# A change to a kernel

A Trainium2 kernel in Tile for eight cores. Each change is traced through the code before it is run; then its result is given, and at the end why.

## The inputs

From the reference program:

~~~python
D_MODEL = 1024
BATCH = 1
SEQ = 512
DEPTH = 1
MIX_WIDTH = D_MODEL
HEAD_DIM = 64
ATTN_WIDTH = MIX_WIDTH // 2
N_Q_HEADS = ATTN_WIDTH // HEAD_DIM
N_KV_HEADS = 2
KV_GROUP = N_Q_HEADS // N_KV_HEADS
KV_WIDTH = N_KV_HEADS * HEAD_DIM
WINDOW = 128
ATTN_BLOCK = 128
LRU_WIDTH = MIX_WIDTH - ATTN_WIDTH
LRU_BLOCKS = 8
LRU_BLOCK_W = LRU_WIDTH // LRU_BLOCKS
CONV_WIDTH = 4
LRU_C = 8.0
IN_SPLITS = [ATTN_WIDTH, ATTN_WIDTH + KV_WIDTH, ATTN_WIDTH + 2 * KV_WIDTH, ATTN_WIDTH + 2 * KV_WIDTH + LRU_WIDTH]
IN_COLS = ATTN_WIDTH + 2 * KV_WIDTH + 2 * LRU_WIDTH
N_EXPERTS = 32
TOP_K = 4
D_EXPERT = D_MODEL
SWIGLU_LIMIT = 7.0
SWIGLU_ALPHA = 1.702
MOE_BLOCK = 256
EPS = 1e-6
kernel_name = "hymba_griffin_swa_sink_moe_adaln"
_drawn_inputs = setup_float32
def setup_float32(seed: int = 0) -> dict:
    key = jax.random.key(0)
    ks = jax.random.split(key, 26)
    L, D, E, F = DEPTH, D_MODEL, N_EXPERTS, D_EXPERT
    nrm = lambda k, shape, s: jax.random.normal(k, shape, jnp.float32) * s
    a0 = jax.random.uniform(ks[13], (L, LRU_WIDTH), jnp.float32, minval=0.9, maxval=0.999)
    root = a0 ** (1.0 / LRU_C)
    return {
        "x": nrm(ks[0], (BATCH, SEQ, D), 1.0),
        "c": nrm(ks[1], (BATCH, D), 1.0),
        "w_ada": nrm(ks[2], (L, D, 6 * D), 0.5 * D ** -0.5),
        "b_ada": nrm(ks[3], (L, 6 * D), 0.02),
        "g_mix": 1.0 + nrm(ks[4], (L, D), 0.05),
        "w_in": nrm(ks[5], (L, D, IN_COLS), D ** -0.5),
        "conv_w": nrm(ks[6], (L, CONV_WIDTH, LRU_WIDTH), CONV_WIDTH ** -0.5),
        "conv_b": nrm(ks[7], (L, LRU_WIDTH), 0.02),
        "w_rg_a": nrm(ks[8], (L, LRU_BLOCKS, LRU_BLOCK_W, LRU_BLOCK_W), LRU_BLOCK_W ** -0.5),
        "b_rg_a": nrm(ks[9], (L, LRU_BLOCKS, LRU_BLOCK_W), 0.02),
        "w_rg_x": nrm(ks[10], (L, LRU_BLOCKS, LRU_BLOCK_W, LRU_BLOCK_W), LRU_BLOCK_W ** -0.5),
        "b_rg_x": nrm(ks[11], (L, LRU_BLOCKS, LRU_BLOCK_W), 0.02),
        "lru_lambda": jnp.log(root) - jnp.log1p(-root),
        "sinks": nrm(ks[12], (L, N_Q_HEADS), 0.5),
        "g_attn_out": 1.0 + nrm(ks[14], (L, ATTN_WIDTH), 0.05),
        "g_lru_out": 1.0 + nrm(ks[15], (L, LRU_WIDTH), 0.05),
        "w_out": nrm(ks[16], (L, MIX_WIDTH, D), MIX_WIDTH ** -0.5),
        "g_ffn": 1.0 + nrm(ks[17], (L, D), 0.05),
        "w_router": nrm(ks[18], (L, D, E), D ** -0.5),
        "b_router": nrm(ks[19], (L, E), 0.01),
        "w_gu": nrm(ks[20], (L, E, D, 2 * F), D ** -0.5),
        "b_gu": nrm(ks[21], (L, E, 2 * F), 0.02),
        "w_down": nrm(ks[22], (L, E, F, D), F ** -0.5),
        "b_down": nrm(ks[23], (L, E, D), 0.02),
        "g_final": 1.0 + nrm(ks[24], (D,), 0.05),
    }
def setup_float32(seed=0):
    import zlib
    import numpy as np
    out = dict(_drawn_inputs(seed))
    spreads = {}
    factors = {'b_rg_a': 33.232,
     'b_rg_x': 7.266,
     'sinks': 8.0,
     'b_router': 3.459,
     'b_gu': 8.0,
     'b_down': 8.0}
    for name, (base, spread) in spreads.items():
        noise = np.random.default_rng([zlib.crc32(name.encode()), seed]).standard_normal(out[name].shape)
        drawn = base * np.exp(spread * noise) if base else spread * noise
        out[name] = __import__('jax').numpy.asarray(drawn.astype(out[name].dtype))
    for name, factor in factors.items():
        out[name] = (out[name] * factor).astype(out[name].dtype)
    return out
def setup_inputs():
    return {k: jnp.asarray(v).astype(jnp.bfloat16) for k, v in setup_float32(0).items()}
~~~

## The kernel

This version passes the check below. Parts that the changes do not touch are left out, as marked.

~~~python
import concourse.bass as bass
import concourse.tile as tile
from concourse import dve_ops, mybir
from concourse.masks import make_identity
F32 = mybir.dt.float32
BF = mybir.dt.bfloat16
I32 = mybir.dt.int32
AF = mybir.ActivationFunctionType
OP = mybir.AluOpType
AX = mybir.AxisListType
NEG = -1.0e30
ALL8 = ("core_a", "core_b", "hbm")
GROUPS = [list(range(8))]
def input_shard_spec():
    return {
        "w_ada": (None, None, ALL8),
        "b_ada": (None, ALL8),
        "conv_w": (None, None, ALL8),
        "conv_b": (None, ALL8),
        "w_rg_a": (None, ALL8, None, None),
        "b_rg_a": (None, ALL8, None),
        "w_rg_x": (None, ALL8, None, None),
# ... lines 23 to 29 left out
def kernel(tc, ins, outs):
    nc = tc.nc
    V, S, T, G = nc.vector, nc.scalar, nc.tensor, nc.gpsimd
    out = outs[0]
    ins = {k: a[tuple(slice(None) for _ in a.shape)] for k, a in ins.items()}
    with tc.sbuf_pool(name="keep", bufs=1) as kp, tc.psum_pool(name="ps", bufs=8) as pp, \
            tc.sbuf_pool(name="wts", bufs=1) as wp, tc.sbuf_pool(name="reg", bufs=1) as rp, \
            tc.tile_pool(name="dr", bufs=1, space=bass.MemoryType.DRAM) as dp:
        KB = 1024
        OFF = dict(x=0, xn=8, hT=16, wada=24, win=36, wout=41, ta=0, tx=2, a=4, om=6, hs=8, ge=10, xc=12, lo=13, P=14,
                   PT=16, mT=18, h2f=20, hoT=24, qx=57, kx=58.25, v=59.25, stage=60, r0=61, r1=65, r2=69, xown=73,
                   gffn=75, junk=77, m=79, mn=81,
                   h2=0, act=9, xT=17, P0=25, P1=29, yT=33, y=41, S=49, acc=53, diag=69, g0=73, g1=74, g2=75, s0=76,
                   s1=77, s2=78, u0=79, u1=80, u2=81, part=0, red0=17, red1=19, red2=21, red3=23, gg=9, xg=13, fin0=33, fin1=37, zf=53, xf=57, fo0=25, fo1=26, junkf=27, junkv=83, ioi=65)
        def sb(shape, dt, name):
            if name in OFF:
                return rp.tile(shape, dt, name=name, tag=name, offset=int(OFF[name] * KB))
            return kp.tile(shape, dt, name=name, tag=name)
        def psf(shape=None):
            return pp.tile(shape or [128, 512], F32, name="psf", tag="ps")
        def psb(shape=None):
            return pp.tile(shape or [128, 1024], BF, name="psb", tag="ps")
        ET = mybir.EngineType
        pid = nc.sync.partition_id()
        pidp = nc.gpsimd.partition_id()
        vecA = sb([14, 128], BF, "vecA")
        vecB = sb([82, 128], BF, "vecB")
# ... lines 57 to 63 left out
        V.memset(wrg[:], 0.0)
        nc.scalar.dma_start(out=vecA[0:8, :], in_=ins["c"][0].rearrange("(k f) -> k f", k=8))
        nc.scalar.dma_start(out=vecA[8:14, :], in_=ins["b_ada"][0].rearrange("(k f) -> k f", k=6))
        for h in range(2):
            nc.sync.dma_start(out=wada[:, 4 * h:4 * h + 4, :],
                              in_=ins["w_ada"][0].rearrange("(k p) f -> p k f", p=128)[:, 4 * h:4 * h + 4, :])
        for i in range(4):
            xl = nc.sync.dma_start(out=x[:, i, :], in_=ins["x"][0, i * 128:(i + 1) * 128, :])
        wi = ins["w_in"][0].rearrange("(k p) f -> p k f", p=128)
        kv = pid // 4
        for dst, start in ((0, pid * 64), (64, pid * 64 + 768), (128, kv * 64 + 512), (192, pid * 64 + 1280),
                           (256, kv * 64 + 640)):
            wl = nc.sync.dma_start(out=win[:, :, dst:dst + 64], in_=wi[:, :, bass.ds(start, 64)])
        wout = sb([128, 8, 1024], BF, "wout")
        stream = [xl, wl]
        streamed = []
        def paced(out_, in_):
            d = nc.sync.dma_start(out=out_, in_=in_)
            tc.add_manual_dep(d.ins, stream[max(0, len(stream) - 3)].ins.name,
                              mybir.DependencyInfo(mybir.DependencyClass.Sync, mybir.DependencyReason.DATA), reason="pace")
            stream.append(d)
            streamed.append(d)
        for h in range(2):
            w2 = ins["w_out"][0, 512 * h:512 * h + 512, :].rearrange("(r p) d -> p r d", p=64)
            for c in range(2):
                paced(wout[64 * h:64 * h + 64, 4 * c:4 * c + 4, :], w2[:, 4 * c:4 * c + 4, :])
        WG, WD = [], []
        for e in range(4):
            wg = ins["w_gu"][0, e].rearrange("(k p) (t f) -> p k t f", p=128, t=2)
            wd = ins["w_down"][0, e].rearrange("(k p) f -> p k f", p=128)
            for c in range(4):
                t = wp.tile([128, 8, 2, 256], BF, name="wgu", tag="w", bufs=12)
                for u in range(2):
                    paced(t[:, :, u, :], wg[:, :, u, c * 256:(c + 1) * 256])
                WG.append(t)
            for c in range(2):
                t = wp.tile([128, 8, 512], BF, name="wdn", tag="w", bufs=12)
                for u in range(2):
                    paced(t[:, 4 * u:4 * u + 4, :], wd[:, 4 * u:4 * u + 4, c * 512:(c + 1) * 512])
                WD.append(t)
        def hold(n, after):
            tc.add_manual_dep(streamed[n].ins, after.ins.name,
                              mybir.DependencyInfo(mybir.DependencyClass.Sync, mybir.DependencyReason.DATA), reason="hold")
        idf = sb([128, 128], F32, "idf")
        idb = sb([128, 128], BF, "idb")
        make_identity(nc, idf[:])
        V.tensor_copy(idb[:], idf[:])
        nc.gpsimd.dma_start(out=vecB[0:8, :], in_=ins["g_mix"][0].rearrange("(k f) -> k f", k=8))
        nc.gpsimd.dma_start(out=vecB[8:16, 0:64], in_=ins["g_attn_out"][0].rearrange("(k f) -> k f", k=8))
        nc.gpsimd.dma_start(out=vecB[8:16, 64:128], in_=ins["g_lru_out"][0].rearrange("(k f) -> k f", k=8))
        nc.gpsimd.dma_start(out=vecB[18:82, :], in_=ins["b_gu"][0].rearrange("e (k f) -> (e k) f", k=16))
        sinkrow = sb([1, 1], BF, "sinkrow")
        xown = sb([64, 1024], BF, "xown")
        gffn = sb([64, 1024], BF, "gffn")
        gfin = sb([64, 1024], BF, "gfin")
        wr = sb([128, 8, 32], BF, "wr")
        brow = sb([1, 32], BF, "brow")
        bdown = sb([32, 1024], BF, "bdown")
        ones = sb([128, 128], BF, "ones")
        V.memset(ones[:], 1.0)
        mask = sb([128, 256], BF, "mask")
        G.memset(mask[:], 0.0)
        G.affine_select(out=mask[:, 0:128], in_=mask[:, 0:128], pattern=[[1, 128]], compare_op=OP.is_gt, fill=NEG,
                        base=0, channel_multiplier=-1)
        G.affine_select(out=mask[:, 128:256], in_=mask[:, 128:256], pattern=[[-1, 128]], compare_op=OP.is_ge, fill=NEG,
                        base=0, channel_multiplier=1)
# ... lines 130 to 136 left out
        G.affine_select(out=triu[:], in_=triu[:], pattern=[[1, 128]], compare_op=OP.is_gt, fill=0.0, base=0,
                        channel_multiplier=-1)
        ioi = sb([128, 512], I32, "ioi")
        G.iota(ioi[:], [[1, 512]], base=-256, channel_multiplier=0)
        iob = sb([128, 512], BF, "iob")
        G.tensor_copy(iob[:], ioi[:])
        L = slice(64, 128)
        qx = sb([128, 516], BF, "qx")
        kx = sb([128, 512], BF, "kx")
        v = sb([128, 4, 64], BF, "v")
        qs = sb([128, 1], F32, "qs")
        V.memset(qs[0:64], 0.125)
        V.memset(qs[64:128], 1.0)
        dg = sb([128, 4, 128], BF, "dg")
        V.memset(dg[:], 0.0)
        sel = sb([128, 4, 64], BF, "sel")
        V.memset(sel[:], 0.0)
        sq = sb([128, 16], F32, "sq")
        ib = idb[:].rearrange("p (r q) -> p r q", r=8)
        V.tensor_reduce(sq[:], ib.rearrange("p r q -> p q r"), axis=AX.X, op=OP.add)
        for i in range(4):
            V.tensor_copy(sel[:, i, 16 * i:16 * i + 16], sq[:])
        lg = sb([64, 40], F32, "lg")
        V.memset(lg[:, 32:40], 3.0e38)
        order = tc.manual_schedule(engines={ET.PE, ET.DVE, ET.Activation})
        order.__enter__()
        S.preload_act_table_set("natural_log_exp_and_others")
        def warm(n):
            for _ in range(n):
                pw = psf()
                T.matmul(pw[:], ones[:], iob[:], start=True, stop=True)
        col = sb([128, 104], F32, "col")
        colb = sb([128, 8], BF, "colb")
# ... lines 170 to 172 left out
        V.tensor_copy(col[:, 0:14], pvA[:, 0:14])
        pm = psf()
        for h in range(2):
            for m in range(6):
# ... lines 177 to 179 left out
            if h == 0:
                modh = sb([128, 6], F32, "modh")
                V.tensor_tensor(modh[:], pm[:, 0:6], col[:, 8:14], OP.add)
        modc = sb([128, 6], F32, "modc")
        V.tensor_tensor(modc[:], pm[:, 6:12], modh[:], OP.add)
        pm2 = psf()
        T.transpose(pm2[0:6, 0:128], modc[:], idf[:])
        modr = sb([6, 128], F32, "modr")
        V.tensor_copy(modr[:], pm2[0:6, 0:128])
        modall = sb([48, 128], F32, "modall")
        with tc.collective(replica_groups=GROUPS, shared_outs=[modall[:]], sems=1) as cc:
            (sem,) = cc.sems
            cc.remote_dma_broadcast_einops(modall[:], modr[:], remote_sem=sem, repeat="R p f -> S (R p) f")
            w0 = cc.wait_inc(sem, 16, acquire=[modall[:]])
        hold(0, w0)
        nc.gpsimd.dma_start(out=lruv[0:4, 64:128], in_=ins["conv_w"][0])
        nc.gpsimd.dma_start(out=lruv[4:5, 64:128], in_=ins["conv_b"])
        nc.gpsimd.dma_start(out=lruv[5:6, 64:128], in_=ins["b_rg_a"][0])
        nc.gpsimd.dma_start(out=lruv[6:7, 64:128], in_=ins["b_rg_x"][0])
        nc.gpsimd.dma_start(out=lruv[7:8, 64:128], in_=ins["lru_lambda"])
        nc.gpsimd.dma_start(out=wrg[64:128, 0, 64:128], in_=ins["w_rg_a"][0, 0])
        nc.gpsimd.dma_start(out=wrg[64:128, 1, 64:128], in_=ins["w_rg_x"][0, 0])
        nc.gpsimd.dma_start(out=sinkrow[:], in_=ins["sinks"])
        moddr = dp.tile([48, 128], F32, name="moddr")
        nc.gpsimd.dma_start(out=moddr[:], in_=modall[:])
        rows = [sb([64, 1024], F32, "r%d" % n) for n in range(4)]
        mdf = moddr[:].rearrange("a b -> (a b)").rearrange("(o f) -> o f", o=1)
        for n, j in enumerate((16, 24, 32, 40)):
            nc.gpsimd.dma_start(out=rows[n][:], in_=mdf[:, j * 128:j * 128 + 1024].broadcast_to([64, 1024]))
        nc.gpsimd.dma_start(out=gffn[:], in_=ins["g_ffn"].broadcast_to([64, 1024]))
        xr4 = ins["x"][0].rearrange("(i r q) d -> r i q d", i=4, r=8)
        for i in range(4):
            nc.gpsimd.dma_start(out=xown[16 * i:16 * i + 16, :],
                                in_=xr4[bass.ds(pidp, 1), i].rearrange("r q d -> (r q) d"))
        nc.gpsimd.dma_start(out=wr[:], in_=ins["w_router"][0].rearrange("(k p) f -> p k f", p=128))
        nc.gpsimd.dma_start(out=brow[:], in_=ins["b_router"])
        nc.gpsimd.dma_start(out=gfin[:], in_=ins["g_final"].rearrange("(o f) -> o f", o=1).broadcast_to([64, 1024]))
        nc.gpsimd.dma_start(out=bdown[:], in_=ins["b_down"][0])
        gt1, B2, A2, gt2 = (rows[n][:] for n in range(4))
        def rstd(dst, ssq, n, p, tmp):
            S.activation(tmp, ssq, AF.Ln, scale=1.0 / n, bias=epsm[0:p, 0:1])
            S.activation(dst, tmp, AF.Exp, scale=-0.5)
        junk = sb([128, 1024], BF, "junk")
        junkv = sb([128, 1024], BF, "junkv")
        ss1 = sb([128, 4], F32, "ss1")
        ln1 = sb([128, 4], F32, "ln1")
        rs1 = sb([128, 4], F32, "rs1")
        xn = sb([128, 4, 1024], BF, "xn")
        pb = [psb([128, 2, 512]) for _ in range(4)]
        def sumsq(i):
            if i % 2 == 0:
                S.activation(junk[:], x[:, i, :], AF.Square, accum_out=ss1[:, i:i + 1])
            else:
                V.scalar_tensor_tensor(junkv[:], x[:, i, :], 1.0, x[:, i, :], OP.mult, OP.mult, accum_out=ss1[:, i:i + 1])
        def norm(i):
            rstd(rs1[:, i:i + 1], ss1[:, i:i + 1], 1024, 128, ln1[:, i:i + 1])
            V.tensor_scalar(xn[:, i, :], x[:, i, :], rs1[:, i:i + 1], None, OP.mult)
            for k in range(8):
                T.transpose(pb[k // 2][:, k % 2, i * 128:(i + 1) * 128], xn[:, i, k * 128:(k + 1) * 128], idb[:])
        sumsq(0)
        sumsq(1)
        norm(0)
        sumsq(2)
        norm(1)
        sumsq(3)
        norm(2)
        norm(3)
        pvB = psb()
        T.transpose(pvB[:, 0:82], vecB[:], idb[0:82, 0:82])
        V.tensor_copy(col[:, 14:96], pvB[:, 0:82])
        bup1 = sb([128, 64], F32, "bup1")
        G.tensor_scalar(bup1[:], col[:, 32:96], 1.0, None, OP.add)
        warm(6)
        pm3 = psf()
        T.transpose(pm3[:, 0:48], modall[:], idf[0:48, 0:48])
        A1 = sb([128, 8], F32, "A1")
        B1 = sb([128, 8], F32, "B1")
        V.scalar_tensor_tensor(A1[:], pm3[:, 8:16], 1.0, col[:, 14:22], OP.add, OP.mult)
        V.tensor_copy(B1[:], pm3[:, 0:8])
        hT = sb([128, 8, 512], BF, "hT")
        for k in range(8):
            ph = pb[k // 2][:, k % 2, :]
            if k in (1, 3, 6):
                S.activation(hT[:, k, :], ph, AF.Identity, scale=A1[:, k:k + 1], bias=B1[:, k:k + 1])
            else:
                V.tensor_scalar(hT[:, k, :], ph, A1[:, k:k + 1], B1[:, k:k + 1], OP.mult, OP.add)
        pvL = psb()
        T.transpose(pvL[:, 0:8], lruv[:], idb[0:8, 0:8])
# ... lines 268 to 274 left out
        V.tensor_scalar(lc[L, 6:7], col[L, 103:104], 0.0, None, OP.min)
        S.activation(lc[L, 4:5], lc[L, 3:4], AF.Exp, scale=-1.0)
        S.activation(lc[L, 5:6], lc[L, 4:5], AF.Ln, bias=1.0)
        V.tensor_tensor(lc[L, 6:7], lc[L, 6:7], lc[L, 5:6], OP.subtract)
# ... lines 279 to 327 left out
        P = sb([128, 4, 256], BF, "P")
        PT = sb([128, 8, 128], BF, "PT")
# ... lines 330 to 335 left out
        S.activation(ta[L], pga[L], AF.Tanh, scale=0.5, bias=lc[L, 0:1])
        S.activation(tx[L], pgx[L], AF.Tanh, scale=0.5, bias=lc[L, 1:2])
        S.activation(ge[L], pk[L], AF.Gelu_apprx_tanh)
        S.preload_act_table_set("natural_log_exp_and_others")
        S.activation(a[L], ta[L], AF.Exp, scale=lc[L, 7:8], bias=lc[L, 7:8])
# ... lines 341 to 346 left out
        S.activation(om[L], om[L], AF.Exp, scale=0.5, bias=epsm[L, 1:2])
# ... lines 348 to 350 left out
        S.activation(es[:], nmx[:], AF.Exp, bias=sink[:])
        V.scalar_tensor_tensor(tx[L], tx[L], 1.0, xc[L], OP.add, OP.mult)
        V.tensor_copy(v[:], pvv[:, 0:256].rearrange("p (i c) -> p i c", i=4))
        V.tensor_tensor(tx[L], tx[L], om[L], OP.mult)
        V.tensor_tensor_scan(hs[L], a[L], tx[L], 0.0, OP.mult, OP.add)
        pt = psb()
        for n in range(4):
            for h in range(2):
                if n or h:
                    T.transpose(pt[:, (2 * n + h) * 128:(2 * n + h) * 128 + 128], P[:, n, h * 128:h * 128 + 128], idb[:])
        S.activation(PT[:, 1:8, :], pt[:, 128:1024].rearrange("p (n k) -> p n k", n=7), AF.Copy)
        po = psf()
        for n in range(4):
            if n:
                T.matmul(po[:, n * 64:n * 64 + 64], PT[:, 2 * n, :], v[:, n - 1, :], start=True, stop=False)
            T.matmul(po[:, n * 64:n * 64 + 64], PT[:, 2 * n + 1, :], v[:, n, :], start=n == 0, stop=True)
        V.tensor_tensor(lo[L], hs[L], ge[L], OP.mult)
        V.tensor_tensor(den[:], den[:], es[:], OP.add)
        V.reciprocal(den[:], den[:])
        plt = psb()
        for n in range(4):
            T.transpose(plt[:, n * 128:n * 128 + 128], lo[:, n * 128:n * 128 + 128], idb[:])
        V.tensor_tensor(stage[:, :, 0:64], po[:, 0:256].rearrange("p (i c) -> p i c", i=4),
                        den[:].unsqueeze(2).broadcast_to([128, 4, 64]), OP.mult)
        S.activation(stage[:, :, 64:128], plt[:, 0:512].rearrange("p (n c) -> p n c", n=4)[:, :, 64:128], AF.Copy)
        m = sb([64, 8, 128], BF, "m")
        with tc.collective(replica_groups=GROUPS, shared_outs=[m[:]], sems=1) as cc:
            (sem,) = cc.sems
            cc.remote_dma_broadcast_einops(m[:], stage[:], remote_sem=sem, rearrange="R (S q) i c -> S (i q) R c")
            w1 = cc.wait_inc(sem, 16, acquire=[m[:]])
        hold(12, w1)
        V.scalar_tensor_tensor(A2, A2, 1.0, gffn[:], OP.add, OP.mult)
        warm(9)
        ss2 = sb([64, 2], F32, "ss2")
        ln2 = sb([64, 2], F32, "ln2")
        rs2 = sb([64, 2], F32, "rs2")
        S.activation(junk[0:64, 0:512].rearrange("p (r c) -> p r c", r=8), m[:, :, 0:64], AF.Square, accum_out=ss2[:, 0:1])
        V.scalar_tensor_tensor(junkv[0:64, 0:512].rearrange("p (r c) -> p r c", r=8), m[:, :, 64:128], 1.0, m[:, :, 64:128],
                               OP.mult, OP.mult, accum_out=ss2[:, 1:2])
        rstd(rs2[:], ss2[:], 512, 64, ln2[:])
        mn = sb([64, 8, 128], BF, "mn")
        V.tensor_scalar(mn[:, :, 0:64], m[:, :, 0:64], rs2[:, 0:1], None, OP.mult)
        V.tensor_scalar(mn[:, :, 64:128], m[:, :, 64:128], rs2[:, 1:2], None, OP.mult)
        pmt = psb([128, 8, 64])
        for r in range(8):
            T.transpose(pmt[:, r, :], mn[:, r, :], idb[0:64, 0:64])
        mT = sb([128, 8, 64], BF, "mT")
        V.tensor_tensor(mT[:], pmt[:], col[:, 22:30].unsqueeze(2).broadcast_to([128, 8, 64]), OP.mult)
        x2 = sb([64, 1024], F32, "x2")
        xa = sb([64, 1024], F32, "h2f")
        ss3 = sb([64, 3], F32, "ss3")
        HS = [slice(0, 512), slice(512, 1024)]
        CH = [slice(0, 512), slice(512, 768), slice(768, 1024)]
        for h in range(3):
            px = psf()
            w = CH[h].stop - CH[h].start
            for r in range(8):
                T.matmul(px[0:64, 0:w], mT[:, r, :], wout[:, r, CH[h]], start=r == 0, stop=r == 7)
            V.tensor_tensor(x2[:, CH[h]], px[0:64, 0:w], gt1[:, CH[h]], OP.mult)
            V.tensor_tensor(x2[:, CH[h]], x2[:, CH[h]], xown[:, CH[h]], OP.add)
            S.activation(junk[0:64, CH[h]], x2[:, CH[h]], AF.Square, accum_out=ss3[:, h:h + 1])
            V.tensor_tensor(xa[:, CH[h]], x2[:, CH[h]], A2[:, CH[h]], OP.mult)
        st = sb([64, 1], F32, "st")
        V.reduce_sum(st[:], ss3[:], axis=AX.X)
        ln3 = sb([64, 1], F32, "ln3")
        rs3 = sb([64, 1], F32, "rs3")
        rstd(rs3[:], st[:], 1024, 64, ln3[:])
        st2 = sb([64, 1024], BF, "st2")
        gat = sb([64, 32], BF, "gat")
# ... lines 420 to 423 left out
        for h in range(2):
            V.scalar_tensor_tensor(st2[:, HS[h]], xa[:, HS[h]], rs3[:], B2[:, HS[h]], OP.mult, OP.add)
            for k in range(4 * h, 4 * h + 4):
                T.transpose(pht[:, k, :], st2[:, k * 128:(k + 1) * 128], idb[0:64, 0:64])
            if h:
                V.tensor_copy(hoT[:, 4:8], pht[:, 4:8])
            else:
                S.activation(hoT[:, 0:4], pht[:, 0:4], AF.Copy)
        yT = sb([128, 8, 512], BF, "yT")
        St = sb([128, 4, 512], BF, "S")
# ... lines 434 to 437 left out
        G.memset(St[:], 0.0)
        plg = psf()
        T.matmul(plg[0:64, 0:32], ones[0:1, 0:64], brow[:], start=True, stop=False)
        for k in range(8):
            T.matmul(plg[0:64, 0:32], hoT[:, k, :], wr[:, k, :], start=False, stop=k == 7)
        V.tensor_copy(lg[:, 0:32], plg[0:64, 0:32])
        t8 = sb([64, 8], F32, "t8")
# ... lines 445 to 455 left out
        sg = sb([64, 1], F32, "sg")
        V.scalar_tensor_tensor(ex[:], ex[:], 1.0, msk[:], OP.mult, OP.mult, accum_out=sg[:])
        V.reciprocal(sg[:], sg[:])
        V.tensor_scalar(gat[:], ex[:], sg[:], None, OP.mult)
        pgt = psb()
        T.transpose(pgt[0:32, 0:64], gat[:], idb[0:64, 0:64])
        gT = sb([32, 64], BF, "gT")
        V.tensor_copy(gT[:], pgt[0:32, 0:64])
        with tc.collective(replica_groups=GROUPS, shared_outs=[h2[:], gr[:]], sems=2) as cc:
            sem, sem2 = cc.sems
            cc.remote_dma_broadcast_einops(h2[:], st2[:], remote_sem=sem, repeat="R (i q) c -> S (R q) i c",
                                           sizes={"i": 4, "q": 16})
            cc.remote_dma_broadcast_einops(gr[:], gT[:], remote_sem=sem2, rearrange="R (S e) c -> S e R c")
            cc.wait_inc(sem2, 16, acquire=[gr[:]])
            w2 = cc.wait_inc(sem, 16, acquire=[h2[:]])
        hold(18, w2)
        grp = sb([4, 4, 8, 16], BF, "grp")
        V.tensor_copy(grp[:], gr[:].rearrange("e r (i q) -> e i r q", i=4))
        pgl = psb()
        for i in range(4):
            T.transpose(pgl[:, 4 * i:4 * i + 4], grp[:, i].rearrange("e r q -> e (r q)"), idb[0:4, 0:4])
        mk = sb([128, 4, 4], BF, "mk")
# ... lines 478 to 483 left out
        y = sb([128, 4, 1024], BF, "y")
        pps = psf()
        for i in range(4):
            T.matmul(pps[:, 4 * i:4 * i + 4], triu[:], mk[:, i, :], start=True, stop=i == 0)
            for k in range(i):
                T.matmul(pps[:, 4 * i:4 * i + 4], ones[:], mk[:, k, :], start=False, stop=k == i - 1)
        for i in range(4):
            T.matmul(pps[:, 16:20], ones[:], mk[:, i, :], start=i == 0, stop=i == 3)
        pos = sb([128, 4, 4], F32, "pos")
        V.scalar_tensor_tensor(pos[:], mk[:], -2000.0, pps[:, 0:16].rearrange("p (i e) -> p i e", i=4), OP.mult, OP.add)
        V.tensor_scalar(pos[:], pos[:], 1744.0, None, OP.add)
        cnti = sb([128, 4, 8], I32, "cnti")
        flag = sb([128, 3, 4], F32, "flag")
# ... lines 497 to 516 left out
        lastpart = []
        def widths(e):
            for key, eng, et in (("t", T, ET.PE), ("v", V, ET.DVE), ("s", S, ET.Activation)):
                _, vals = nc.values_load_multi_w_load_instructions(
                    cnti[0:1, e, :], engines=(et,), min_val=1, max_val=512,
                    skip_runtime_bounds_check_because="DVE clamps them")
                rs = [eng.shape_register(8 * e + k) for k in range(8)]
                eng.move_shape(rs[0:4], [[(1, v)] for v in vals[0:4]])
                eng.move_shape(rs[4:8], [[(1, v)] for v in vals[4:8]])
                regs[key, e] = rs
        def dyn(ap, key, e, k):
            return ap.shape_from_register(regs[key, e][k])
        def evac(e, n, out_, in_, k=0):
            if n % 2:
                S.activation(dyn(out_, "s", e, k), dyn(in_, "s", e, k), AF.Copy)
            else:
                V.tensor_copy(dyn(out_, "v", e, k), dyn(in_, "v", e, k))
        def onehot(e):
            for i in range(4):
                V.tensor_scalar(dyn(Ps[e % 2][:, i, :], "v", e, 1), dyn(iob[:], "v", e, 1), pos[:, i, e:e + 1], None,
                                OP.is_equal)
        def gather(e):
            for k in range(8):
                pg = psf()
                for i in range(4):
                    T.matmul(dyn(pg[:], "t", e, 0), h2[:, i, k * 128:(k + 1) * 128], dyn(Ps[e % 2][:, i, :], "t", e, 0),
                             start=i == 0, stop=i == 3)
                evac(e, k, xT[:, k, :], pg[:])
        def up(e, f):
            w = WG[e * 4 + f // 2]
            o = (f % 2) * 128
# ... lines 548 to 558 left out
            return e, f, s_, u
        def up_post(e, f, s_, u):
            uv = dyn(u[:], "v", e, 0)
            V.tensor_scalar(uv, uv, 8.0, -6.0, OP.min, OP.max)
            V.custom_op(dve_ops.TENSOR_TENSOR_REDUCE, out=dyn(act[:, f, :], "v", e, 0), in0=uv, in1=dyn(s_[:], "v", e, 0), s1=1.0)
        def down(e, d):
            py = psf()
            w = WD[e * 2 + d // 4]
            for f in range(8):
                T.matmul(dyn(py[:], "t", e, 0), w[:, f, (d % 4) * 128:(d % 4) * 128 + 128], dyn(act[:, f, :], "t", e, 0),
                         start=f == 0, stop=f == 7)
            evac(e, d, yT[:, d, :], py[:])
        def select(e):
            for j in range(4):
                pS = psf()
                for i in range(4):
                    o, m_ = pS[:, i * 128:i * 128 + 128], diag[:, e * 4 + i, :]
                    if j:
                        o, m_ = dyn(o, "t", e, 1 + j), dyn(m_, "t", e, 1 + j)
                    T.matmul(o, Ps[e % 2][:, i, j * 128:j * 128 + 128], m_, start=True, stop=True)
                if j == 0:
                    S.activation(St[:, 0, :], pS[:], AF.Copy)
                else:
                    evac(e, j, St[:, j, :], pS[:], 4 + j)
        def rows_of(e, j):
            for h in range(2):
                pt_ = psf()
# ... lines 586 to 598 left out
                else:
                    V.tensor_scalar(dyn(yo, "v", e, 4 + j), dyn(pt_[:], "v", e, 4 + j), flag[:, j - 1, e:e + 1], None, OP.mult)
        def scatter(e, i):
            for h in range(2):
                pa = psf()
# ... lines 604 to 615 left out
        if True:
            gather(0)
            widths(0)
            for e in range(4):
                late = None
                for f in range(8):
# ... lines 622 to 624 left out
                    late = now
                    if e and f == 0:
                        for j in range(4):
                            rows_of(e - 1, j)
                    if e and 2 <= f < 6:
                        scatter(e - 1, f - 2)
                    if e < 3 and f == 6:
                        widths(e + 1)
                        onehot(e + 1)
# ... lines 634 to 637 left out
                for d in range(8):
                    down(e, d)
            lastpart.append(sb([128, 4, 1024], BF, "part"))
            part = lastpart[0]
            for j in range(4):
                rows_of(3, j)
            red = [sb([128, 1024], BF, "red%d" % i) for i in range(4)]
            got = []
            with tc.collective(replica_groups=GROUPS, shared_outs=[r[:] for r in red], sems=4) as cc:
                for i in range(4):
                    scatter(3, i)
                    cc.remote_dma_broadcast_einops(red[i][:], part[:, i, :], remote_sem=cc.sems[i],
                                                   rearrange="R (S q) c -> S (R q) c")
                for i in range(4):
                    cc.wait_inc(cc.sems[i], 16, acquire=[red[i][:]])
        S.preload_act_table_set("natural_log_exp_and_others")
        gg = sb([64, 1024], F32, "gg")
        xg = sb([64, 1024], F32, "xg")
        G.tensor_tensor(gg[:], gt2, gfin[:], OP.mult)
        G.tensor_tensor(xg[:], x2[:], gfin[:], OP.mult)
        xf = sb([64, 1024], F32, "xf")
        zf = sb([64, 1024], F32, "zf")
        ss4 = sb([64, 3], F32, "ss4")
        pr = [psf(), psf()]
        for h in range(2):
            T.matmul(pr[h][0:64, :], gT[:], bdown[:, HS[h]], start=True, stop=False)
        for i in range(4):
            for h in range(2):
                T.matmul(pr[h][0:64, :], sel[:, i, :], red[i][:, HS[h]], start=False, stop=i == 3)
        jf = sb([64, 1024], BF, "junkf")
        for h in range(2):
            V.tensor_tensor(xf[:, HS[h]], pr[h][0:64, :], gt2[:, HS[h]], OP.mult)
            V.tensor_tensor(xf[:, HS[h]], xf[:, HS[h]], x2[:, HS[h]], OP.add)
            S.activation(jf[:, HS[h]], xf[:, HS[h]], AF.Square, accum_out=ss4[:, h:h + 1])
        for h in range(2):
            V.tensor_tensor(zf[:, HS[h]], pr[h][0:64, :], gg[:, HS[h]], OP.mult)
            if h == 0:
                V.tensor_tensor(zf[:, HS[h]], zf[:, HS[h]], xg[:, HS[h]], OP.add)
                V.tensor_tensor(ss4[:, 2:3], ss4[:, 0:1], ss4[:, 1:2], OP.add)
            else:
                V.tensor_tensor(zf[:, HS[h]], zf[:, HS[h]], xg[:, HS[h]], OP.add)
        ln4 = sb([64, 1], F32, "ln4")
        rs4 = sb([64, 1], F32, "rs4")
        rstd(rs4[:], ss4[:, 2:3], 1024, 64, ln4[:])
        fo = [sb([64, 512], BF, "fo%d" % h) for h in range(2)]
        fin = [sb([128, 4, 512], BF, "fin%d" % h) for h in range(2)]
        V.tensor_scalar(fo[0][:], zf[:, HS[0]], rs4[:], None, OP.mult)
        S.activation(fo[1][:], zf[:, HS[1]], AF.Copy, scale=rs4[:])
        order.__exit__(None, None, None)
        ov = out[0].rearrange("(i p) d -> p i d", p=128)
        with tc.collective(replica_groups=GROUPS, shared_outs=[f[:] for f in fin], sems=2) as cc:
            for h in range(2):
                cc.remote_dma_broadcast_einops(fin[h][:], fo[h][:], remote_sem=cc.sems[h], repeat="R (i q) c -> S (R q) i c",
                                               sizes={"i": 4, "q": 16})
            for h in range(2):
                cc.wait_inc(cc.sems[h], 16, acquire=[fin[h][:]])
                nc.sync.dma_start(out=ov[:, :, HS[h]], in_=fin[h][:])
~~~

## The check

Each version is built for the chip and then run in the instruction-level simulator with its race detector on. The run must end, and the outputs must be finite and agree with the reference within bounds. A version can fail by a data race, a semaphore race, a deadlock, NaN or inf, wrong values, a read of memory that it has not written, or a refusal by the build. The simulator fills memory that was never written with NaN and refuses most reads of bytes that still belong to an earlier tile. Tile gives a tile its slot at its first write; tiles of one tag take their slots in the order in which the code first writes them, while other ready work may be reordered; a deadlock over slots is found when the kernel is built.

## Change 1, to the kernel above

~~~diff
--- before.py
+++ after.py
@@ -40,7 +40,7 @@
                    PT=16, mT=18, h2f=20, hoT=24, qx=57, kx=58.25, v=59.25, stage=60, r0=61, r1=65, r2=69, xown=73,
                    gffn=75, junk=77, m=79, mn=81,
                    h2=0, act=9, xT=17, P0=25, P1=29, yT=33, y=41, S=49, acc=53, diag=69, g0=73, g1=74, g2=75, s0=76,
-                   s1=77, s2=78, u0=79, u1=80, u2=81, part=0, red0=17, red1=19, red2=21, red3=23, gg=9, xg=13, fin0=33, fin1=37, zf=53, xf=57, fo0=25, fo1=26, junkf=27, junkv=83, ioi=65)
+                   s1=77, s2=78, u0=79, u1=80, u2=81, part=0, red0=17, red1=19, red2=21, red3=23, gg=9, xg=13, fin0=33, fin1=37, zf=53, xf=57, fo=25, junkf=27, junkv=20, junkw=26, ioi=65)
         def sb(shape, dt, name):
             if name in OFF:
                 return rp.tile(shape, dt, name=name, tag=name, offset=int(OFF[name] * KB))
@@ -71,9 +71,11 @@
             xl = nc.sync.dma_start(out=x[:, i, :], in_=ins["x"][0, i * 128:(i + 1) * 128, :])
         wi = ins["w_in"][0].rearrange("(k p) f -> p k f", p=128)
         kv = pid // 4
+        wls = []
         for dst, start in ((0, pid * 64), (64, pid * 64 + 768), (128, kv * 64 + 512), (192, pid * 64 + 1280),
                            (256, kv * 64 + 640)):
             wl = nc.sync.dma_start(out=win[:, :, dst:dst + 64], in_=wi[:, :, bass.ds(start, 64)])
+            wls.append(wl)
         wout = sb([128, 8, 1024], BF, "wout")
         stream = [xl, wl]
         streamed = []
@@ -101,9 +103,10 @@
                 for u in range(2):
                     paced(t[:, 4 * u:4 * u + 4, :], wd[:, 4 * u:4 * u + 4, c * 512:(c + 1) * 512])
                 WD.append(t)
-        def hold(n, after):
-            tc.add_manual_dep(streamed[n].ins, after.ins.name,
-                              mybir.DependencyInfo(mybir.DependencyClass.Sync, mybir.DependencyReason.DATA), reason="hold")
+        def hold(held, after):
+            for d in held:
+                tc.add_manual_dep(d.ins, after.ins.name,
+                                  mybir.DependencyInfo(mybir.DependencyClass.Sync, mybir.DependencyReason.DATA), reason="hold")
         idf = sb([128, 128], F32, "idf")
         idb = sb([128, 128], BF, "idb")
         make_identity(nc, idf[:])
@@ -115,7 +118,7 @@
         sinkrow = sb([1, 1], BF, "sinkrow")
         xown = sb([64, 1024], BF, "xown")
         gffn = sb([64, 1024], BF, "gffn")
-        gfin = sb([64, 1024], BF, "gfin")
+        gfin = sb([128, 512], BF, "gfin")
         wr = sb([128, 8, 32], BF, "wr")
         brow = sb([1, 32], BF, "brow")
         bdown = sb([32, 1024], BF, "bdown")
@@ -149,13 +152,18 @@
         V.memset(qs[64:128], 1.0)
         dg = sb([128, 4, 128], BF, "dg")
         V.memset(dg[:], 0.0)
-        sel = sb([128, 4, 64], BF, "sel")
-        V.memset(sel[:], 0.0)
+        sel = sb([128, 4, 2, 128], BF, "sel")
+        G.memset(sel[:], 0.0)
         sq = sb([128, 16], F32, "sq")
         ib = idb[:].rearrange("p (r q) -> p r q", r=8)
         V.tensor_reduce(sq[:], ib.rearrange("p r q -> p q r"), axis=AX.X, op=OP.add)
         for i in range(4):
-            V.tensor_copy(sel[:, i, 16 * i:16 * i + 16], sq[:])
+            for h in range(2):
+                V.tensor_copy(sel[:, i, h, 64 * h + 16 * i:64 * h + 16 * i + 16], sq[:])
+        fold = sb([128, 128], F32, "fold")
+        for h in range(2):
+            V.tensor_copy(fold[:, 64 * h:64 * h + 64], idf[:, 0:64])
+            V.tensor_tensor(fold[:, 64 * h:64 * h + 64], fold[:, 64 * h:64 * h + 64], idf[:, 64:128], OP.add)
         lg = sb([64, 40], F32, "lg")
         V.memset(lg[:, 32:40], 3.0e38)
         order = tc.manual_schedule(engines={ET.PE, ET.DVE, ET.Activation})
@@ -191,7 +199,7 @@
             (sem,) = cc.sems
             cc.remote_dma_broadcast_einops(modall[:], modr[:], remote_sem=sem, repeat="R p f -> S (R p) f")
             w0 = cc.wait_inc(sem, 16, acquire=[modall[:]])
-        hold(0, w0)
+        hold(wls[2:] + streamed[0:3], w0)
         nc.gpsimd.dma_start(out=lruv[0:4, 64:128], in_=ins["conv_w"][0])
         nc.gpsimd.dma_start(out=lruv[4:5, 64:128], in_=ins["conv_b"])
         nc.gpsimd.dma_start(out=lruv[5:6, 64:128], in_=ins["b_rg_a"][0])
@@ -202,10 +210,14 @@
         nc.gpsimd.dma_start(out=sinkrow[:], in_=ins["sinks"])
         moddr = dp.tile([48, 128], F32, name="moddr")
         nc.gpsimd.dma_start(out=moddr[:], in_=modall[:])
-        rows = [sb([64, 1024], F32, "r%d" % n) for n in range(4)]
+        rows = [sb([64, 1024], F32, "r%d" % n) for n in range(3)]
+        gt2 = sb([128, 512], F32, "gt2")
         mdf = moddr[:].rearrange("a b -> (a b)").rearrange("(o f) -> o f", o=1)
-        for n, j in enumerate((16, 24, 32, 40)):
+        for n, j in enumerate((16, 24, 32)):
             nc.gpsimd.dma_start(out=rows[n][:], in_=mdf[:, j * 128:j * 128 + 1024].broadcast_to([64, 1024]))
+        for h in range(2):
+            nc.gpsimd.dma_start(out=gt2[64 * h:64 * h + 64, :],
+                                in_=mdf[:, 5120 + 512 * h:5632 + 512 * h].broadcast_to([64, 512]))
         nc.gpsimd.dma_start(out=gffn[:], in_=ins["g_ffn"].broadcast_to([64, 1024]))
         xr4 = ins["x"][0].rearrange("(i r q) d -> r i q d", i=4, r=8)
         for i in range(4):
@@ -213,9 +225,11 @@
                                 in_=xr4[bass.ds(pidp, 1), i].rearrange("r q d -> (r q) d"))
         nc.gpsimd.dma_start(out=wr[:], in_=ins["w_router"][0].rearrange("(k p) f -> p k f", p=128))
         nc.gpsimd.dma_start(out=brow[:], in_=ins["b_router"])
-        nc.gpsimd.dma_start(out=gfin[:], in_=ins["g_final"].rearrange("(o f) -> o f", o=1).broadcast_to([64, 1024]))
+        for h in range(2):
+            nc.gpsimd.dma_start(out=gfin[64 * h:64 * h + 64, :],
+                                in_=ins["g_final"].rearrange("(o f) -> o f", o=1)[:, 512 * h:512 * h + 512].broadcast_to([64, 512]))
         nc.gpsimd.dma_start(out=bdown[:], in_=ins["b_down"][0])
-        gt1, B2, A2, gt2 = (rows[n][:] for n in range(4))
+        gt1, B2, A2 = (rows[n][:] for n in range(3))
         def rstd(dst, ssq, n, p, tmp):
             S.activation(tmp, ssq, AF.Ln, scale=1.0 / n, bias=epsm[0:p, 0:1])
             S.activation(dst, tmp, AF.Exp, scale=-0.5)
@@ -227,29 +241,27 @@
         xn = sb([128, 4, 1024], BF, "xn")
         pb = [psb([128, 2, 512]) for _ in range(4)]
         def sumsq(i):
-            if i % 2 == 0:
+            if i != 2:
                 S.activation(junk[:], x[:, i, :], AF.Square, accum_out=ss1[:, i:i + 1])
             else:
                 V.scalar_tensor_tensor(junkv[:], x[:, i, :], 1.0, x[:, i, :], OP.mult, OP.mult, accum_out=ss1[:, i:i + 1])
         def norm(i):
-            rstd(rs1[:, i:i + 1], ss1[:, i:i + 1], 1024, 128, ln1[:, i:i + 1])
             V.tensor_scalar(xn[:, i, :], x[:, i, :], rs1[:, i:i + 1], None, OP.mult)
             for k in range(8):
                 T.transpose(pb[k // 2][:, k % 2, i * 128:(i + 1) * 128], xn[:, i, k * 128:(k + 1) * 128], idb[:])
         sumsq(0)
         sumsq(1)
-        norm(0)
         sumsq(2)
-        norm(1)
+        rstd(rs1[:, 0:2], ss1[:, 0:2], 1024, 128, ln1[:, 0:2])
         sumsq(3)
-        norm(2)
-        norm(3)
+        rstd(rs1[:, 2:4], ss1[:, 2:4], 1024, 128, ln1[:, 2:4])
+        for i in range(4):
+            norm(i)
         pvB = psb()
         T.transpose(pvB[:, 0:82], vecB[:], idb[0:82, 0:82])
         V.tensor_copy(col[:, 14:96], pvB[:, 0:82])
         bup1 = sb([128, 64], F32, "bup1")
         G.tensor_scalar(bup1[:], col[:, 32:96], 1.0, None, OP.add)
-        warm(6)
         pm3 = psf()
         T.transpose(pm3[:, 0:48], modall[:], idf[0:48, 0:48])
         A1 = sb([128, 8], F32, "A1")
@@ -378,14 +390,14 @@
             (sem,) = cc.sems
             cc.remote_dma_broadcast_einops(m[:], stage[:], remote_sem=sem, rearrange="R (S q) i c -> S (i q) R c")
             w1 = cc.wait_inc(sem, 16, acquire=[m[:]])
-        hold(12, w1)
+        hold(streamed[12:15], w1)
         V.scalar_tensor_tensor(A2, A2, 1.0, gffn[:], OP.add, OP.mult)
         warm(9)
         ss2 = sb([64, 2], F32, "ss2")
         ln2 = sb([64, 2], F32, "ln2")
         rs2 = sb([64, 2], F32, "rs2")
         S.activation(junk[0:64, 0:512].rearrange("p (r c) -> p r c", r=8), m[:, :, 0:64], AF.Square, accum_out=ss2[:, 0:1])
-        V.scalar_tensor_tensor(junkv[0:64, 0:512].rearrange("p (r c) -> p r c", r=8), m[:, :, 64:128], 1.0, m[:, :, 64:128],
+        V.scalar_tensor_tensor(sb([64, 512], BF, "junkw")[:, :].rearrange("p (r c) -> p r c", r=8), m[:, :, 64:128], 1.0, m[:, :, 64:128],
                                OP.mult, OP.mult, accum_out=ss2[:, 1:2])
         rstd(rs2[:], ss2[:], 512, 64, ln2[:])
         mn = sb([64, 8, 128], BF, "mn")
@@ -410,6 +422,9 @@
             V.tensor_tensor(x2[:, CH[h]], x2[:, CH[h]], xown[:, CH[h]], OP.add)
             S.activation(junk[0:64, CH[h]], x2[:, CH[h]], AF.Square, accum_out=ss3[:, h:h + 1])
             V.tensor_tensor(xa[:, CH[h]], x2[:, CH[h]], A2[:, CH[h]], OP.mult)
+        x2p = sb([128, 512], F32, "x2p")
+        for h in range(2):
+            nc.gpsimd.dma_start(out=x2p[64 * h:64 * h + 64, :], in_=x2[:, HS[h]])
         st = sb([64, 1], F32, "st")
         V.reduce_sum(st[:], ss3[:], axis=AX.X)
         ln3 = sb([64, 1], F32, "ln3")
@@ -461,6 +476,10 @@
         T.transpose(pgt[0:32, 0:64], gat[:], idb[0:64, 0:64])
         gT = sb([32, 64], BF, "gT")
         V.tensor_copy(gT[:], pgt[0:32, 0:64])
+        gTp = sb([32, 2, 128], BF, "gTp")
+        G.memset(gTp[:], 0.0)
+        for h in range(2):
+            G.tensor_copy(gTp[:, h, 64 * h:64 * h + 64], gT[:])
         with tc.collective(replica_groups=GROUPS, shared_outs=[h2[:], gr[:]], sems=2) as cc:
             sem, sem2 = cc.sems
             cc.remote_dma_broadcast_einops(h2[:], st2[:], remote_sem=sem, repeat="R (i q) c -> S (R q) i c",
@@ -468,7 +487,7 @@
             cc.remote_dma_broadcast_einops(gr[:], gT[:], remote_sem=sem2, rearrange="R (S e) c -> S e R c")
             cc.wait_inc(sem2, 16, acquire=[gr[:]])
             w2 = cc.wait_inc(sem, 16, acquire=[h2[:]])
-        hold(18, w2)
+        hold(streamed[18:21], w2)
         grp = sb([4, 4, 8, 16], BF, "grp")
         V.tensor_copy(grp[:], gr[:].rearrange("e r (i q) -> e i r q", i=4))
         pgl = psb()
@@ -651,44 +670,39 @@
                 for i in range(4):
                     cc.wait_inc(cc.sems[i], 16, acquire=[red[i][:]])
         S.preload_act_table_set("natural_log_exp_and_others")
-        gg = sb([64, 1024], F32, "gg")
-        xg = sb([64, 1024], F32, "xg")
-        G.tensor_tensor(gg[:], gt2, gfin[:], OP.mult)
-        G.tensor_tensor(xg[:], x2[:], gfin[:], OP.mult)
-        xf = sb([64, 1024], F32, "xf")
-        zf = sb([64, 1024], F32, "zf")
-        ss4 = sb([64, 3], F32, "ss4")
-        pr = [psf(), psf()]
-        for h in range(2):
-            T.matmul(pr[h][0:64, :], gT[:], bdown[:, HS[h]], start=True, stop=False)
+        gg = sb([128, 512], F32, "gg")
+        xg = sb([128, 512], F32, "xg")
+        G.tensor_tensor(gg[:], gt2[:], gfin[:], OP.mult)
+        G.tensor_tensor(xg[:], x2p[:], gfin[:], OP.mult)
+        xf = sb([128, 512], F32, "xf")
+        zf = sb([128, 512], F32, "zf")
+        ss4 = sb([128, 1], F32, "ss4")
+        pr = psf()
+        for h in range(2):
+            T.matmul(pr[:], gTp[:, h, :], bdown[:, HS[h]], start=h == 0, stop=False)
         for i in range(4):
             for h in range(2):
-                T.matmul(pr[h][0:64, :], sel[:, i, :], red[i][:, HS[h]], start=False, stop=i == 3)
-        jf = sb([64, 1024], BF, "junkf")
-        for h in range(2):
-            V.tensor_tensor(xf[:, HS[h]], pr[h][0:64, :], gt2[:, HS[h]], OP.mult)
-            V.tensor_tensor(xf[:, HS[h]], xf[:, HS[h]], x2[:, HS[h]], OP.add)
-            S.activation(jf[:, HS[h]], xf[:, HS[h]], AF.Square, accum_out=ss4[:, h:h + 1])
-        for h in range(2):
-            V.tensor_tensor(zf[:, HS[h]], pr[h][0:64, :], gg[:, HS[h]], OP.mult)
-            if h == 0:
-                V.tensor_tensor(zf[:, HS[h]], zf[:, HS[h]], xg[:, HS[h]], OP.add)
-                V.tensor_tensor(ss4[:, 2:3], ss4[:, 0:1], ss4[:, 1:2], OP.add)
-            else:
-                V.tensor_tensor(zf[:, HS[h]], zf[:, HS[h]], xg[:, HS[h]], OP.add)
-        ln4 = sb([64, 1], F32, "ln4")
-        rs4 = sb([64, 1], F32, "rs4")
-        rstd(rs4[:], ss4[:, 2:3], 1024, 64, ln4[:])
-        fo = [sb([64, 512], BF, "fo%d" % h) for h in range(2)]
+                T.matmul(pr[:], sel[:, i, h, :], red[i][:, HS[h]], start=False, stop=i == 3 and h == 1)
+        jf = sb([128, 512], BF, "junkf")
+        V.tensor_tensor(xf[:], pr[:], gt2[:], OP.mult)
+        V.tensor_tensor(xf[:], xf[:], x2p[:], OP.add)
+        S.activation(jf[:], xf[:], AF.Square, accum_out=ss4[:])
+        V.tensor_tensor(zf[:], pr[:], gg[:], OP.mult)
+        V.tensor_tensor(zf[:], zf[:], xg[:], OP.add)
+        psum = psf()
+        T.matmul(psum[:, 0:1], fold[:], ss4[:], start=True, stop=True)
+        ln4 = sb([128, 1], F32, "ln4")
+        rs4 = sb([128, 1], F32, "rs4")
+        rstd(rs4[:], psum[:, 0:1], 1024, 128, ln4[:])
+        fo = sb([128, 512], BF, "fo")
         fin = [sb([128, 4, 512], BF, "fin%d" % h) for h in range(2)]
-        V.tensor_scalar(fo[0][:], zf[:, HS[0]], rs4[:], None, OP.mult)
-        S.activation(fo[1][:], zf[:, HS[1]], AF.Copy, scale=rs4[:])
+        V.tensor_scalar(fo[:], zf[:], rs4[:], None, OP.mult)
         order.__exit__(None, None, None)
         ov = out[0].rearrange("(i p) d -> p i d", p=128)
         with tc.collective(replica_groups=GROUPS, shared_outs=[f[:] for f in fin], sems=2) as cc:
             for h in range(2):
-                cc.remote_dma_broadcast_einops(fin[h][:], fo[h][:], remote_sem=cc.sems[h], repeat="R (i q) c -> S (R q) i c",
-                                               sizes={"i": 4, "q": 16})
+                cc.remote_dma_broadcast_einops(fin[h][:], fo[64 * h:64 * h + 64, :], remote_sem=cc.sems[h],
+                                               repeat="R (i q) c -> S (R q) i c", sizes={"i": 4, "q": 16})
             for h in range(2):
                 cc.wait_inc(cc.sems[h], 16, acquire=[fin[h][:]])
                 nc.sync.dma_start(out=ov[:, :, HS[h]], in_=fin[h][:])
~~~

### Trace

1. The diff in order.
 - `OFF`: `fo0`/`fo1` become `fo=25`, `junkv` moves from 83 to 20, `junkw=26` is added.
 - `wls` collects the five `win` loads, and `hold` takes a list.
 - `gfin` becomes [128,512] BF. `sel` becomes [128,4,2,128] with its memset on G. `fold` [128,128] F32 is new.
 - `hold(wls[2:] + streamed[0:3], w0)`.
 - `r3` gives way to `gt2` [128,512] F32, filled by two DMAs; `gfin` is filled by two DMAs.
 - `sumsq` splits its work differently, `rstd` runs on column pairs, and `warm(6)` goes.
 - The holds on `w1` and `w2` widen to `streamed[12:15]` and `streamed[18:21]`. `junkw` replaces a later use of `junkv`.
 - `x2p` and `gTp` are new.
 - The tail runs on [128,512] with one accumulation bank `pr`, one small bank `psum`, and one `fo`.

2. `junkv` at 20. It is [128,1024] BF, 2 KiB, so bytes 20 to 22 KiB. `hT` is 8 KiB at 16 to 24, so `junkv` lies inside it. Could `hT` need the slot while `junkv` is still live? The one printed use is `sumsq(2)` on V. That comes before the norms, and V first writes `hT` (k=0) after them in the manual order. Of the other tenants, `xn` ends at 16 and `wada` starts at 24; `h2f`, `xT` and `red1`/`red2` come later. The second use of the base is renamed, so the life ends before `hT`. No printed line touches `junkv` later.

3. `junkw` at 26. It is [64,512] BF, 1 KiB, so 26 to 27. `wada` covers 24 to 36 (8·768·2 = 12 KiB), and its readers feed `modr`, which precedes `w0` and so `w1`. `hoT` is 24 to 25. `P0` is 25 to 29, and its printed readers are in the expert loop. Could a writer of `P0` be hoisted ahead of `junkw`? `onehot` writes it on V, which is under `manual_schedule`, and the printed call sits inside that loop. The first fill for e=0 is in a left-out line and is not guessed at. The operand shapes agree: out rearranged to [64,8,64], both inputs `m[:, :, 64:128]`, all from partition 0.

4. Holds on `w0`. Question: does `w0` depend on a load that now waits for it? The chain is `wada`, `vecA` → `pm` → `modc` → `pm2` → `modr` → broadcast → `w0`. No printed link reads `win` or `wout`. `x` is not held, and `sumsq` reads only `x`. In `paced`, `stream` starts as [xl, wl]. `streamed[0]` and `[1]` pace on `xl`, and `streamed[2]` on `wl`, which is `wls[4]`, held on `w0`. `streamed[3]` paces on `streamed[0]`. All edges point from `w0` to loads, so no cycle forms.

5. Holds on `w1` and `w2`. `streamed` 0 to 3 are `wout`, 4 to 11 are `WG` of e=0, 12 to 15 are `WD` of e=0, and 16 to 23 are `WG` of e=1. Items 12 to 14 are read by `down(0)`, after `w1`. Items 18 to 20 are read by `up(1, ...)`, after `w2`. `wout` (0 to 3) is read after `w1` but is not held on it. The pool has 12 slots and e=0 plus e=1 use 6+6, so no slot has to free before these loads. Middle item 15 paces on 12, which waits for `w1`, and `w1` needs only `stage`. The last item held, 20, reaches nothing that feeds `w2`.

6. Norm regrouping. ACT runs squares 0 and 1, then Ln/Exp on columns 0:2, square 3, then Ln/Exp on 2:4; V runs square 2. Every column of `ss1` is written before the `rstd` that reads it: column 2 by V ahead of all norms, column 3 by ACT immediately before. V's norms come after its square, so V does not wait on itself. The four `pb` banks plus `pvB`, `pm3` and `pvL` are seven of eight at most, and `pm2` is read before them. Removing `warm(6)` removes no wait that another instruction needs.

7. `gt2`, `gfin`, `x2p`. The rows loop keeps 16, 24 and 32 for `gt1`, `B2`, `A2`. `gt2` reads `mdf` 5120:5632 for h=0 and 5632:6144 for h=1; 40·128 = 5120 and 48·128 = 6144, so the range is exact. `gfin` takes 0:512 and 512:1024. `x2p` copies `x2[:, HS[h]]` to partitions 64h:64h+64, F32 to F32, after the `CH` loop that writes all of `x2`. Both halves of each are filled before G or V reads them, under the new names.

8. `sel` and `gTp`. `sel[:, i, h, 64h+16i : 64h+16i+16]` gets `sq`. First trip: i=0, h=0, columns 0:16. Middle: i=2, h=0, 32:48. Last: i=3, h=1, 112:128. The rest is zero from G, which V's copies wait on. So `sel[:, i, h, :]` puts rows 16i+q of half h on partitions 64h+16i+q. `gTp[:, h, 64h:64h+64]` holds `gT`, the rest zero, all on partitions 0 to 31. G reads only SBUF.

9. The `pr` bank. Ten matmuls write [128,512] F32, exactly one 2 KiB bank. The first, `gTp` with h=0, carries `start=True` over all 128 partitions; the other nine carry False, and the last (i=3, h=1) stops. Does a second group's start clear the `has_written` bits of a partial sum, as the Trainium skill's PSUM page warns? Only one start falls in this bank, and `psum` is another tile. Zero weights meet finite `red` and `bdown`, so the unused half adds zero.

10. `fold`. It is `idf[:, 0:64] + idf[:, 64:128]` in both halves, so fold[p,m]=1 where p%64 = m%64. The matmul gives ss4[m%64] + ss4[m%64+64], the 1024-wide sum on both halves. Both operands are F32, and `psum[:, 0:1]` is written in full before ACT's Ln reads it. ACT may read PSUM, per the Trainium skill's PSUM page.

11. Tail slots. `gg` is 9 to 11, `xg` 13 to 15, `zf` 53 to 55, `xf` 57 to 59, `fo` 25 to 26, `junkf` 27 to 28; `red3` ends at 25 and `fin0` starts at 33. None overlap. G is outside the manual order; could `gg` be hoisted before `act` takes 9 to 17? Its inputs `gt2` and `gfin` arrive early, so nothing in its operands excludes this; its start offset is unchanged, its range shrinks from 9–13 to 9–11, and the printed G work ahead of it only grows. A small residue remains.

12. Output broadcast. `fo[64h:64h+64, :]` is [64,512], split as i=4, q=16, into `fin[h]` [128,4,512]. The source of h=1 starts at partition 64, which is a slice of dim 0. The row order 16i+q matches step 8.

13. Space. Keep changes by +1.5 (`sel`) +0.5 (`fold`) −2 (`r3` to `gt2`) −1 (`gfin`) +2 (`x2p`) +0.5 (`gTp`) KiB, about +1.5 KiB, while the top of reg falls from 85 to 83. Growth is nil.

14. Weighing. No certain fault was found. The riskiest new access is `junkv` inside `hT`'s bytes, closed by the rename to `junkw` that leaves `sumsq(2)` as its last printed use. What is left is a slot deadlock through left-out fills of `P0` or a hoisted G product. The forecast is a pass.

Verdict before the run: it passes the check (chance of passing: 83 in 100).

### Result

The version passed the check.

## Why change 1 passed

A near version deadlocked:

~~~text
concourse.bass_interp.DeadlockException: Deadlock detected!
Tile hT_445 (needed by I-446, InstTensorScalarPtr from kernel.py::277) is waiting for a slot of tag 'hT' (without tag= or offset=, a tile's tag is its name) of pool 'reg' (bufs=1); live tiles on the bytes of that tag's free slots: junkv_381.
Tile yT_728 (needed by I-734, InstMemset from kernel.py::452) is waiting for a slot of tag 'yT' (without tag= or offset=, a tile's tag is its name) of pool 'reg' (bufs=1); live tiles on the bytes of that tag's free slots: win_117.
[cut]
~~~

From that version to this one:

~~~diff
--- before.py
+++ after.py
@@ -41,5 +41,5 @@
                    gffn=75, junk=77, m=79, mn=81,
                    h2=0, act=9, xT=17, P0=25, P1=29, yT=33, y=41, S=49, acc=53, diag=69, g0=73, g1=74, g2=75, s0=76,
-                   s1=77, s2=78, u0=79, u1=80, u2=81, part=0, red0=17, red1=19, red2=21, red3=23, gg=9, xg=13, fin0=33, fin1=37, zf=53, xf=57, fo=25, junkf=27, junkv=20, ioi=65)
+                   s1=77, s2=78, u0=79, u1=80, u2=81, part=0, red0=17, red1=19, red2=21, red3=23, gg=9, xg=13, fin0=33, fin1=37, zf=53, xf=57, fo=25, junkf=27, junkv=20, junkw=26, ioi=65)
         def sb(shape, dt, name):
             if name in OFF:
@@ -398,5 +398,5 @@
         rs2 = sb([64, 2], F32, "rs2")
         S.activation(junk[0:64, 0:512].rearrange("p (r c) -> p r c", r=8), m[:, :, 0:64], AF.Square, accum_out=ss2[:, 0:1])
-        V.scalar_tensor_tensor(junkv[0:64, 0:512].rearrange("p (r c) -> p r c", r=8), m[:, :, 64:128], 1.0, m[:, :, 64:128],
+        V.scalar_tensor_tensor(sb([64, 512], BF, "junkw")[:, :].rearrange("p (r c) -> p r c", r=8), m[:, :, 64:128], 1.0, m[:, :, 64:128],
                                OP.mult, OP.mult, accum_out=ss2[:, 1:2])
         rstd(rs2[:], ss2[:], 512, 64, ln2[:])
~~~

The place most likely to break was `junkv=20`. That tile is 2 KiB at 20 to 22 KiB, inside `hT` (8 KiB from 16). A slot is released only after its tile's last access. In the near version `junkv` was still written by the `V.scalar_tensor_tensor(...)` that reads `m[:, :, 64:128]`, after the `m` exchange. `cc.wait_inc` holds no engine itself, but the reads of `m` wait for the count that every core's push of its `stage` adds to, and `stage` depends on `hT` through the projections (those lines are partly left out). Under `manual_schedule` V also reaches that later write only after its own `hT` writes, which the printed lines show. So `hT` needed `junkv` released, and `junkv`'s last use needed `hT`. The message names the first half: `hT_445`, needed by I-446, waits while `junkv_381` lives on its bytes; the second half follows from the code. The `yT_728` line, waiting on `win_117`, is likely a consequence, since `win` feeds the same blocked projections.

The differing lines give that later write its own tile, `sb([64, 512], BF, "junkw")` with `junkw=26`. `junkv`'s only printed use is then `sumsq(2)`, which V issues before its first `hT` write, so the slot frees in time. `junkw` at 26 to 27 KiB lies in `wada`'s old bytes (24 to 36), which are read before `modr` and so before `m`; `P0` takes 25 to 29 in the expert code. The rule comes from the message and Tile's slot behaviour. In the kernel before the change `junkv=83` overlapped no printed `OFF` entry, which protected both uses.

On a chip. No chip run of this version is shown, and a pass in the simulator leaves that open.

The trace in hindsight. The forecast was right. Step 2 decided it: it placed `junkv` inside `hT` and closed on the rename, and the near version's deadlock shows that this was the live risk. Step 6 claims more than the printed lines show in "seven of eight at most": `pb` holds four banks, and with `pvB`, `pm3` and `pvL` that is seven named, but `psf`/`psb` tiles in left-out lines are not counted, so only "seven among the printed tiles" holds. The pass settles the doubts of steps 3 and 11, the left-out first fill of `P0` and a hoisted G product, for the build. Step 3 rested on left-out lines for e=0. It is also wrong that the printed readers of `P0` are in the expert loop: the one printed call that reads it, `gather(0)`, stands before that loop, though still after `junkw`'s write. Step 13's sum checks: 1.5 + 0.5 − 2 − 1 + 2 + 0.5 = 1.5 KiB.

To carry over. When a scratch tile is moved onto bytes that a later tile will take, list every use of the scratch name and check that its last one does not depend on the later tile.
